# Transformer stack with recurrent mixer, attention and grouped mixture of experts

A Trainium2 kernel in Tile, and a series of changes to it. Each change is traced through the code, then its result is given.

The kernel runs `ffn`, `mixer` and `ffn` for each of two layers over 256 tokens of width 1024, then attention, a recurrence and a grouped mixture of experts. `Weights` loads fp32 blocks and `pump` splits each half, other than the `ada` and `pad` ones, into a high part on the scalar engine and a low remainder on the vector or GpSimd engine, and the weight matmuls add three of the four part products in one-bank PSUM tiles. Small jobs such as `setup` and `bias_rows` are generators queued on `bg`, which `tick` and `step` advance between matmul groups. In the last stage `mix_vec` forms the residual and its scaled copy, `route` picks groups and splits the copy into `h2s`, and `gather` and `scatter` move tokens through the experts. The framework tracks reads and writes of tiles and places the semaphores, while tags and their slot counts limit how many tiles live at once.

## The inputs

The reference program's inputs, by name, type and shape:

~~~text
x: float32 [1, 256, 1024]
w_in: float32 [2, 1024, 7168]
b_merge: float32 [2, 2048]
sc_w: float32 [2, 3, 1024]
rc_w: float32 [2, 4, 1024]
rc_b: float32 [2, 1024]
rg_w: float32 [2, 2, 4, 256, 256]
rg_b: float32 [2, 2, 1024]
a_param: float32 [2, 1024]
w_out_conv: float32 [2, 1024, 1024]
w_out_rnn: float32 [2, 1024, 1024]
w_o: float32 [2, 1024, 1024]
ffn_w1: float32 [2, 2, 1024, 5632]
ffn_w2: float32 [2, 2, 2816, 1024]
ln_g: float32 [2, 3, 1024]
ln_b: float32 [2, 3, 1024]
c_2: float32 [1, 1024]
w_ada_2: float32 [1, 1024, 6144]
b_ada_2: float32 [1, 6144]
norm1_g_2: float32 [1, 1024]
norm2_g_2: float32 [1, 1024]
w_in_2: float32 [1, 1024, 4168]
lb_logits_2: float32 [2, 512]
rec_out_g_2: float32 [1, 512]
q_norm_g_2: float32 [1, 64]
k_norm_g_2: float32 [1, 64]
idx_k_norm_g_2: float32 [1, 64]
idx_k_norm_b_2: float32 [1, 64]
attn_out_g_2: float32 [1, 512]
rel_bias_2: float32 [32, 8]
w_out_2: float32 [1, 1024, 1024]
w_rg_2: float32 [1, 1024, 4]
b_rg_2: float32 [1, 4]
w_re_2: float32 [1, 1024, 16]
b_re_2: float32 [1, 16]
w1_2: float32 [1, 16, 1024, 512]
w3_2: float32 [1, 16, 1024, 512]
w2_2: float32 [1, 16, 512, 1024]
~~~

## The kernel

This version passes the check below. Parts that the changes do not touch are left out, as marked.

~~~python
import math
from collections import deque
from contextlib import ExitStack
import concourse.bass as bass
import concourse.tile as tile
from concourse import mybir
from concourse._compat import with_exitstack
F32 = mybir.dt.float32
F32R = mybir.dt.float32r
I32 = mybir.dt.int32
U8 = mybir.dt.uint8
AF = mybir.ActivationFunctionType
ALU = mybir.AluOpType
AX = mybir.AxisListType
PSUM = bass.MemoryType.PSUM
D = 1024
S = 256
DEPTH = 2
DFF = 2816
NPAIR = DFF // 128
ALPHA = (2.0 * DEPTH) ** 0.25
LN_EPS = 1e-5
EPS = 1e-6
NRAW = 5
NSPLIT = 6
NSTAG = 5
OFF_B, OFF_C, OFF_V, OFF_XR, OFF_YR, OFF_G = 0, 1024, 2048, 3072, 4096, 5120
Z_RQ, Z_RF, Z_RI, Z_RG, Z_AQ, Z_AK, Z_AV, Z_IQ, Z_IK = 0, 512, 1024, 1536, 2048, 2560, 3072, 3584, 4096
ZSEQ = (Z_RF, Z_RQ, Z_IK, Z_IQ, Z_AK, Z_RG, Z_AV, Z_RI)
ATT_AT = Z_RI
PLAN = (
    "100 000 511 010 000 001 022 000 101 010 010 010 010 010 100 030 110 000 111 011 000 010 100 001 121 "
    "200 301 000 200 030 140 000 000 012 340 010 000 002 004 110 011 001 003 820 000 100 702 200 013 013 "
    "150 000 000 001 001 240 101 200 100 001 112 320 531 420 415 202 001 101 000 401 100 000 110"
).split()
POOL = "00101011001011000111100110100011100001"
LAG_V, LAG_P = 1, 3
LVS = 161
NW = 3
LVD = 215
BSD = 155
RGAP = 0
# ... lines 43 to 47 left out
V_BM, V_SC, V_RC, V_RCB, V_RGB, V_AP, V_LAYER = 0, 16, 40, 72, 80, 96, 104
V_BADA = 2 * V_LAYER
V_N1 = V_BADA + 48
V_N2 = V_N1 + 8
V_C = V_N2 + 8
V_LB = V_C + 8
NV = V_LB + 8
ADA = 16
GATES = (1, 1)
NLAST = 2
M_WORK, M_GP = 1.2, 2
L_EXP, L_SQ, L_ROOT, L_MUL, L_SCAN = 99, 0.6, 1.0, 2, 0.5
NSPARE = 2
NPRE0, NPRE, NPRE2 = 0, 3, 2
BACK0, TURN0 = 2, 1
TURN15 = 2
PIECES = ((0, 512), (512, 512))
NEG = -1.0e30
BUCKETS = (8, 12, 16, 23, 32, 46, 64, 91)
BIG = 99.0
R_QG, R_KG, R_IG, R_IB, R_AO, R_RO, R_BR, R_C, NROW = 0, 64, 128, 192, 256, 768, 1280, 1300, 2324
C_IOTA, C_LT, C_MASK, C_SCAN, C_W4, NCONST = 128, 256, 384, 1408, 1664, 1668
LEVELS = (1, 2, 4, 8, 16, 32, 64)
def ada_block(l, j, p):
    n = 2 * l + j
    return ADA * n + p - 6 if n < 3 and 6 <= p < 6 + ADA else None
# ... lines 74 to 124 left out
def moe_order():
    def first(e):
        return [("m1", e, q) for q in range(4)] + [("m3", e, q) for q in range(4)]
    order = first(0)
    for e in range(16):
        if e < 15:
            order.extend(first(e + 1))
        order.extend(("m2", e, q) for q in range(4))
    return order
class Weights:
    def __init__(self, tc, blocks, order, raw_pool, split_pool):
        self.nc = tc.nc
        self.gp = self.lo = 0
        self.blocks, self.order = blocks, order
        self.raw_pool, self.split_pool = raw_pool, split_pool
        self.nb = (len(order) + 1) // 2
        self.raw, self.split = {}, {}
        self.spare_pool, self.spare, self.nspare = None, set(), 0
        self.used = [0] * self.nb
        self.nload = self.nfree = self.nsplit = self.ntake = self.live = 0
    def load(self, n=NRAW, parts=1):
        while self.nload < self.nb:
            if self.nload - self.nfree - len(self.spare) < n:
                t = self.raw_pool.tile([128, 2048], F32, tag="raw", name="raw")
            elif len(self.spare) < self.nspare:
                t = self.spare_pool.tile([128, 2048], F32, tag="spare", bufs=self.nspare, name="spare")
# ... lines 151 to 165 left out
    def pump(self, n=1):
        while n > 0 and self.nsplit < len(self.order):
            h = self.nsplit
            kind = self.order[h][0]
            if kind in ("ada", "pad"):
                if kind == "pad":
                    self.use(h)
                self.nsplit += 1
                continue
            if self.live >= NSPLIT or h // 2 not in self.raw:
                return
            r = self.raw[h // 2][:, (h % 2) * 1024:(h % 2) * 1024 + 1024]
            t = self.split_pool.tile([128, 2, 1024], F32R, tag="split", name="split")
            self.nc.scalar.copy(t[:, 0], r)
            pool = self.gp and h % self.gp == 0
            if 0 < self.lo <= h < self.lo + len(POOL):
                pool = POOL[h - self.lo] == "1"
            eng = self.nc.gpsimd if pool else self.nc.vector
            eng.tensor_sub(t[:, 1], r, t[:, 0].bitcast(F32))
            self.split[h] = t
            self.use(h)
            self.nsplit += 1
            self.live += 1
            n -= 1
    def take(self, *key):
        if self.order[self.ntake][0] == "pad":
            self.ntake += 1
        h = self.ntake
        assert self.order[h] == key, (self.order[h], key)
        self.ntake += 1
        if key[0] == "ada":
            return self.raw[h // 2][:, (h % 2) * 1024:(h % 2) * 1024 + 1024]
        while h not in self.split:
            n = self.nsplit
            self.pump(1)
            assert self.nsplit > n, "weights run dry"
        return self.split.pop(h)
    def release(self, n=1):
        self.live -= n
    def release_raw(self):
        self.use(self.ntake - 1)
@with_exitstack
def kernel_body(ctx, tc, x, blocks, vecs, lnrows, consts, rows, bias_w, wr, out):
# ... lines 209 to 211 left out
    cpool = ctx.enter_context(tc.tile_pool(name="cpool", bufs=1))
    raw_pool = ctx.enter_context(tc.tile_pool(name="rawp", bufs=NRAW))
    split_pool = ctx.enter_context(tc.tile_pool(name="splitp", bufs=NSPLIT))
    apool = ctx.enter_context(tc.tile_pool(name="apool", bufs=1))
    W = Weights(tc, blocks, order, raw_pool, split_pool)
    bg, bg2, bg3, soon = deque(), deque(), deque(), deque()
    def slots(n):
        for _ in range(n):
            yield BIG
# ... lines 221 to 229 left out
    def tick():
        for q, n in zip((bg, bg2, bg3), next(turns, "111")):
            for _ in range(int(n)):
                if q and next(q[0], None) is None:
                    q.popleft()
    def spend():
        W.release(1)
        W.pump(1)
        tick()
    def flush():
        while bg or bg2 or bg3:
            step(0.01)
    def done(n=1, pump=None, work=None):
        W.release(n)
        W.pump(n if pump is None else pump)
        if soon:
            soon.popleft()()
        step(M_WORK if work is None else work)
    xres = apool.tile([128, 2, 1024], F32, name="xres")
    ident = cpool.tile([128, 128], F32, name="ident")
    vec = cpool.tile([128, NV], F32, name="vec")
    modc = cpool.tile([128, 48], F32, name="modc")
    lruc = cpool.tile([128, 2, 2, 8], F32, name="lruc")
    eps = cpool.tile([128, 2], F32, name="eps")
    tiny = cpool.tile([128, 1], F32, name="tiny")
# ... lines 255 to 264 left out
    p1 = s1.enter_context(tc.tile_pool(name="p1", bufs=1))
    acc_pool = ctx.enter_context(tc.tile_pool(name="accp", bufs=4, space=PSUM))
    mm_pool = ctx.enter_context(tc.tile_pool(name="mmp", bufs=2, space=PSUM))
    o_pool = ctx.enter_context(tc.tile_pool(name="op", bufs=2, space=PSUM))
    turn_ = [0, True]
    def o_tile(name="o"):
        return o_pool.tile([128, 512], F32, tag="o", name=name)
    def mm_tile():
        turn_[0] ^= 1
        if turn_[0] and turn_[1]:
            return o_tile("mmo")
        return mm_pool.tile([128, 512], F32, tag="mm", name="mm")
    def preload(func):
        nc.scalar.activation(tiny, eps[:, 0:1], func)
    def split_out(dst_hi, dst_lo, src):
        nc.scalar.copy(dst_hi, src)
        nc.vector.tensor_sub(dst_lo, src, dst_hi.bitcast(F32))
    def ws(ps, half, xT, mid=None):
        w = half.rearrange("p h (k c) -> p h k c", k=8)
        for k in range(8):
            nc.tensor.matmul(ps, w[:, 0, k], xT[:, 0, k], start=(k == 0), stop=False)
            nc.tensor.matmul(ps, w[:, 0, k], xT[:, 1, k], start=False, stop=False)
            nc.tensor.matmul(ps, w[:, 1, k], xT[:, 0, k], start=False, stop=(k == 7))
            if mid and k == 3:
                mid()
    def group(keys, xT, then=None, mid=None):
        ps = mm_tile()
        for q, key in enumerate(keys):
            half = W.take(*key)
            ws(ps[:, q * 256:q * 256 + 256], half, xT, mid)
            (then or done)()
        return ps
    def tz(ps, T, half, q, xT):
        w = half.rearrange("p h (k c) -> p h k c", k=2)
        for i, (hx, hw, kk) in enumerate(((0, 0, 0), (0, 0, 1), (0, 1, 0), (0, 1, 1), (1, 0, 0), (1, 0, 1))):
            nc.tensor.matmul(ps, xT[:, hx, 2 * q + kk, T * 128:T * 128 + 128], w[:, hw, kk], start=(q == 0 and i == 0),
                             stop=(q == 3 and i == 5))
    begun = []
    def begin(keys, xT, mid=None):
        ps = [mm_tile(), mm_tile()]
        halves = []
        for q in range(4):
            halves.append(W.take(*keys[q]))
            tz(ps[0], 0, halves[q], q, xT)
            if mid and q == 1:
                mid()
                for k in range(2):
                    tz(ps[1], 1, halves[k], k, xT)
            elif mid and q > 1:
                tz(ps[1], 1, halves[q], q, xT)
        begun.append((ps, halves, xT, mid))
    def finish(work=1.3, spend=None):
# ... lines 317 to 321 left out
        for q in range(4):
# ... lines 323 to 325 left out
            else:
                done(1, work=work)
    def ts(acc, T, half, act, first, last):
        a = act[:, :, T * 128:T * 128 + 128]
        for hx, hw in ((0, 0), (0, 1), (1, 0)):
            for n in range(2):
                nc.tensor.matmul(acc[T][n], a[:, hx], half[:, hw, n * 512:n * 512 + 512],
                                 start=(first and hx == 0 and hw == 0), stop=(last and hx == 1))
    def new_xT():
        return apool.tile([128, 2, 8, 256], F32R, tag="xT", name="xT")
    def to_xT(xT, src, T, new=mm_tile, mid=None):
        todo = []
        def after():
            while todo:
                lo, ptv, hi = todo.pop(0)
                nc.vector.tensor_sub(lo, ptv, hi.bitcast(F32))
        for j in range(2):
            pt = new()
            for i in range(4):
                nc.tensor.transpose(pt[:, i * 128:i * 128 + 128], src[:, (4 * j + i) * 128:(4 * j + i + 1) * 128], ident)
            ptv = pt.rearrange("p (k t) -> p k t", k=4)
            hi, lo = (xT[:, i, 4 * j:4 * j + 4, T * 128:T * 128 + 128] for i in range(2))
            nc.scalar.copy(hi, ptv)
            todo.append((lo, ptv, hi))
            if mid and j == 0:
                after()
                mid()
        return after
    def load_ln(to, i):
        g = p1.tile([128, 2, 1024], F32, tag="lng", name="lng")
        nc.gpsimd.dma_start(g, bass.AP(tensor=lnrows.tensor, offset=lnrows.offset + i * 2048,
                                       ap=[[0, 128], [1, 2048]]).rearrange("p (a d) -> p a d", a=2))
        to.append(g)
    def ln_vec(T, acc, to, mid=None):
        g = to[0]
        s = p1.tile([128, 1024], F32, tag="grp4", bufs=1, name="lns")
        st = p1.tile([128, 2, 6], F32, tag="lnst", bufs=2, name="lnst")
        mv = p1.tile([128, 4], F32, tag="lnmv", bufs=2, name="lnmv")
        for n in range(2):
            sl = slice(n * 512, n * 512 + 512)
            nc.vector.scalar_tensor_tensor(s[:, sl], xres[:, T, sl], ALPHA, acc[T][n], op0=ALU.mult, op1=ALU.add)
            nc.vector.bn_stats(st[:, n], s[:, sl])
            if n == 0 and mid:
                mid()
        nc.vector.bn_aggr(mv[:, 0:2], st)
        nc.scalar.activation(mv[:, 2:3], mv[:, 1:2], AF.Sqrt, bias=eps[:, 0:1], scale=1.0)
        nc.vector.reciprocal(mv[:, 3:4], mv[:, 2:3])
        for n in range(2):
            sl = slice(n * 512, n * 512 + 512)
            nc.vector.scalar_tensor_tensor(s[:, sl], s[:, sl], mv[:, 0:1], g[:, 0, sl], op0=ALU.subtract, op1=ALU.mult)
            nc.vector.scalar_tensor_tensor(xres[:, T, sl], s[:, sl], mv[:, 3:4], g[:, 1, sl], op0=ALU.mult, op1=ALU.add)
    def acc_tile():
        return acc_pool.tile([128, 512], F32, tag="acc", name="acc")
    def new_acc():
        return [[acc_tile() for _ in range(2)] for _ in range(2)]
    def tail(keys, acts, acc, vec_fn, tr_fn, xn=None, plan=None):
        halves = [W.take(*k) for k in keys]
        last = len(halves) - 1
        def sweep(T, i, n):
            a = acts[i][:, :, T * 128:T * 128 + 128]
            for hx, hw in ((0, 0), (0, 1), (1, 0)):
                nc.tensor.matmul(acc[T][n], a[:, hx], halves[i][:, hw, n * 512:n * 512 + 512], start=False,
                                 stop=(i == last and hx == 1))
        def spent(T, i):
            if T:
                done(1, pump=int(len(W.split) < (4 if plan else NPRE0)), work=0)
        def half_pass(T, mid=None, rest=None):
# ... lines 393 to 398 left out
            for n in range(2):
                for i in range(last - NLAST + 1, last + 1):
                    sweep(T, i, n)
                    if n:
                        spent(T, i)
                if mid and n == 0:
                    mid()
        preload(AF.Sqrt)
        half_pass(0)
        rest = vec_fn(0, None)
        W.gp = 1
        if plan:
            half_pass(1, None, rest)
            after = tr_fn(0, mm_tile)
# ... lines 413 to 417 left out
            rest()
        if plan:
            begin(plan, xn)
            W.gp = 0
            tr_fn(1, acc_tile)()
        else:
            tr_fn(1, mm_tile)
    def root(dst, ssum, scale):
        nc.scalar.activation(dst, ssum, AF.Sqrt, bias=eps[:, 1:2], scale=scale)
        nc.vector.reciprocal(dst, dst)
    def mod_row(dst, i):
        nc.gpsimd.dma_start(dst, bass.AP(tensor=mrow.tensor, offset=mrow.offset + i * 1024, ap=[[0, 128], [1, 1024]]))
    def rms_in(acc, g, xT):
        xn = {}
        def vec_fn(T, mid):
            ln_vec(T, acc, g, mid)
            t = p1.tile([128, 1024], F32, tag=("gely", "xc")[T], name="xn")
            def rest():
                ss = p1.tile([128, 4], F32, tag="lnmv2", bufs=2, name="ss")
                sq = p1.tile([128, 512], F32, tag="t512", bufs=3, name="sq")
# ... lines 438 to 449 left out
    def ffn(l, j, xT, last):
        acc = new_acc()
        hs = {}
        first = 2 * l + j
        g = []
        if first < 3:
            cb = p1.tile([128, 1024], F32, tag="gr", name="cb")
            junk = p1.tile([128, 1024], F32, tag="gi", name="junk")
        else:
            bg.append(modulation())
        def pair(p):
            turn = [0]
            def then():
                W.release()
                turn[0] += 1
                if turn[0] == 1:
                    W.pump(1)
                    if p == 2:
                        turn_early()
            ps = group([("w1", l, j, p, 0), ("w1", l, j, p, 1)], xT, then)
            sl = p1.tile([128, 512], F32, tag="t512", bufs=3, name="sl")
            nc.scalar.activation(sl[:, 0:256], ps[:, 0:256], AF.Silu)
            h32 = p1.tile([128, 256], F32, tag="t256", bufs=4, name="h32")
            nc.vector.scalar_tensor_tensor(h32, ps[:, 256:512], 0.5, sl[:, 0:256], op0=ALU.mult, op1=ALU.mult)
            W.pump(1)
            ht = p1.tile([128, 2, 256], F32R, tag="h2k", bufs=8, name="ht")
            split_out(ht[:, 0], ht[:, 1], h32)
            hs[p] = ht
            c = ada_block(l, j, p)
            if c is not None:
                if p == 6:
                    nc.scalar.activation(cb, cb, AF.Silu)
                w = W.take("ada", c)
                nc.vector.scalar_tensor_tensor(junk, w, 1.0, cb, op0=ALU.mult, op1=ALU.mult, accum_out=modc[:, c:c + 1])
                W.release_raw()
            step(1.2)
# ... lines 486 to 488 left out
        def early(T):
            sl = p1.tile([128, 512], F32, tag="t512", bufs=3, name="sl")
            nc.scalar.activation(sl[:, 0:256], eb[T][:, 0:256], AF.Silu)
            nc.vector.scalar_tensor_tensor(sl[:, 256:512], eb[T][:, 256:512], 0.5, sl[:, 0:256], op0=ALU.mult, op1=ALU.mult)
            sls[T] = sl
        def turn_early():
            pt = mm_tile()
            for T in range(2):
                for q in range(2):
                    o = q * 256 + T * 128
                    nc.tensor.transpose(pt[:, o:o + 128], sls[T][:, 256 + q * 128:384 + q * 128], ident)
            for q in range(2):
                ht = p1.tile([128, 2, 256], F32R, tag="h2k", bufs=8, name="ht")
                split_out(ht[:, 0], ht[:, 1], pt[:, q * 256:q * 256 + 256])
                hs[q] = ht
        early(0)
        finish(work=0)
        early(1)
        W.pump(4)
        for p in range(2, NPAIR):
            pair(p)
            if p == 3:
                load_ln(g, 3 * l + 2 * j)
                if first < 3:
                    nc.gpsimd.dma_start(cb, bass.AP(tensor=rows.tensor, offset=rows.offset + R_C, ap=[[0, 128], [1, 1024]]))
            if 2 <= p <= NPAIR - NSTAG + 1:
                h = W.take("w2", l, j, p - 2)
                for T in range(2):
                    ts(acc, T, h, hs[p - 2], p == 2, False)
                done(1)
        flush()
# ... lines 520 to 528 left out
    def mixer(l, xT):
        v0 = l * V_LAYER
        def col(o):
            return vec[:, v0 + o:v0 + o + 1]
        def early():
            eb = begun[0][0]
            ev = []
            def out(T):
                t = p1.tile([128, 512], F32, tag="t512", bufs=3, name="ev")
                nc.scalar.copy(t, eb[T])
                ev.append(t)
            out(0)
            finish()
            out(1)
            pts = [mm_tile(), mm_tile()]
            for T in range(2):
                for i in range(4):
                    o = (i % 2) * 256 + T * 128
                    nc.tensor.transpose(pts[i // 2][:, o:o + 128], ev[T][:, i * 128:i * 128 + 128], ident)
            return pts
        W.gp = M_GP
        za = p1.tile([128, 2, 8, 256], F32R, tag="za", name="za")
        hg = p1.tile([128, 2, 8, 256], F32R, tag="hg", name="hg")
        for grp in range(2):
            b = 4 * grp
            gely = p1.tile([128, 4, 256], F32, tag="gely", name="gely")
            xc = p1.tile([128, 4, 256], F32, tag="xc", name="xc")
            gi = p1.tile([128, 4, 256], F32, tag="gi", name="gi")
            gr = p1.tile([128, 4, 256], F32, tag="gr", name="gr")
            aa = p1.tile([128, 4, 256], F32, tag="grp4", name="aa")
            xch = {}
            for i in (0, 2):
# ... lines 561 to 567 left out
                for q in range(2):
                    xp = p1.tile([128, 260], F32, tag="xp", bufs=2, name="xp")
# ... lines 570 to 572 left out
                for q in range(2):
# ... lines 574 to 578 left out
                    xh = p1.tile([128, 2, 256], F32R, tag="h2k", bufs=8, name="xch")
# ... lines 580 to 600 left out
            def lru(grp=grp, b=b, gely=gely, xc=xc, gi=gi, gr=gr, aa=aa):
# ... lines 602 to 609 left out
                for f in (0, 2):
                    a2 = p1.tile([128, 512], F32, tag="t512", bufs=3, name="a2")
# ... lines 612 to 631 left out
            for i in (0, 2):
                pcs = []
                for q in range(2):
# ... lines 635 to 642 left out
                    cs = p1.tile([128, 256], F32, tag="t256", bufs=4, name="cs")
                    nc.scalar.copy(cs, ps[:, 0:256])
                    pc = p1.tile([128, 260], F32, tag="xp", bufs=2, name="pc")
                    nc.vector.memset(pc[:, 0:2], 0.0)
                    nc.vector.tensor_mul(pc[:, 2:258], ps[:, 256:512], cs)
                    cv = p1.tile([128, 256], F32, tag="t256", bufs=4, name="cv")
# ... lines 649 to 671 left out
        def merge(i):
# ... lines 673 to 676 left out
            m2 = p1.tile([128, 512], F32, tag="t512", bufs=3, name="m2")
            nc.vector.tensor_mul(m2, ps, gs)
            m1 = p1.tile([128, 256], F32, tag="t256", bufs=4, name="m1")
            nc.vector.tensor_add(m1, m2[:, 0:256], m2[:, 256:512])
            mt = p1.tile([128, 2, 256], F32R, tag="h2k", bufs=8, name="mt")
            split_out(mt[:, 0], mt[:, 1], m1)
            ms[i] = mt
        for i in range(8):
            ps = group([("in", l, OFF_G, 8 * q + i) for q in range(2)], xT)
            gs = p1.tile([128, 512], F32, tag="gs", bufs=2, name="gs")
# ... lines 687 to 709 left out
    def setup():
        z = p1.tile([128, 6, 16], F32, name="sp")
        zv = [z[:, i] for i in range(6)]
        for l in range(2):
            nc.vector.tensor_scalar(z[:, 0, 8 * l:8 * l + 8], vec[:, l * V_LAYER + V_AP:l * V_LAYER + V_AP + 8],
                                    -1.0, None, op0=ALU.mult)
        nc.scalar.activation(zv[1], zv[0], AF.Abs)
        nc.scalar.activation(zv[1], zv[1], AF.Exp, scale=-1.0)
        nc.vector.tensor_scalar(zv[2], zv[1], 2.0, None, op0=ALU.add)
        nc.vector.reciprocal(zv[2], zv[2])
        nc.vector.tensor_mul(zv[1], zv[1], zv[2])
        nc.vector.tensor_mul(zv[2], zv[1], zv[1])
        n = 9
        nc.vector.tensor_scalar(zv[3], zv[2], 1.0 / (2 * n + 1), 1.0 / (2 * n - 1), op0=ALU.mult, op1=ALU.add)
        yield 0.6
        for k in range(n - 2, -1, -1):
            nc.vector.tensor_mul(zv[3], zv[3], zv[2])
            nc.vector.tensor_scalar(zv[3], zv[3], 1.0 / (2 * k + 1), None, op0=ALU.add)
        yield 1.2
        nc.vector.tensor_mul(zv[3], zv[3], zv[1])
        nc.vector.tensor_scalar(zv[0], zv[0], 0.0, None, op0=ALU.max)
        nc.vector.scalar_tensor_tensor(zv[3], zv[3], 2.0, zv[0], op0=ALU.mult, op1=ALU.add)
        for l in range(2):
            nc.vector.tensor_scalar(lruc[:, l, 0], z[:, 3, 8 * l:8 * l + 8], -8.0, None, op0=ALU.mult)
            nc.vector.tensor_scalar(lruc[:, l, 1], z[:, 3, 8 * l:8 * l + 8], 8.0, None, op0=ALU.mult)
        yield 0.5
# ... lines 736 to 738 left out
    wrs = cpool.tile([128, 8, 20], F32, name="wrs")
    brow = cpool.tile([128, 20], F32, name="brow")
    def modulation():
# ... lines 742 to 749 left out
        mr = p1.tile([128, 512], F32, tag="t512", bufs=3, name="mr")
# ... lines 751 to 753 left out
        for tag, i in (("gi", 1), ("gr", 0)):
            t = p1.tile([128, 1024], F32, tag=tag, name="norm1")
# ... lines 756 to 764 left out
    def bias_rows():
        bw = p1.tile([128, 512], F32, tag="t512", bufs=3, name="bw")
        ext_s = p1.tile([128, 512], F32, tag="t512", bufs=3, name="ext_s")
        relb = p1.tile([32, 8], F32, name="relb")
        nc.gpsimd.dma_start(bw[0:32], bias_w[:, 0:512])
        nc.gpsimd.dma_start(relb, bias_w[:, 512:520])
        yield BIG
        ps = mm_tile()
        nc.tensor.matmul(ps[0:8, :], relb, bw[0:32], start=True, stop=True)
        nc.scalar.copy(ext_s[0:8], ps[0:8, :])
        nc.gpsimd.dma_start(bass.AP(tensor=scr.tensor, offset=scr.offset, ap=[[512, 8], [4096, 128], [1, 512]]),
                            ext_s[0:8, None, :].to_broadcast([8, 128, 512]))
        yield 0.1
    xT = new_xT()
    to_xT(xT, xres[:, 0], 0, mid=lambda: W.pump(1))()
    W.pump(1)
    begin([("e1", 0, 0, q) for q in range(4)], xT, lambda: (to_xT(xT, xres[:, 1], 1, acc_tile)(), W.pump(4)))
    nc.scalar.dma_start(vec, vecs)
    bg.append(setup())
    bg.append(bias_rows())
    for l in range(DEPTH):
        for part in range(3):
            if part == 1:
                xT = mixer(l, xT)
            else:
                xT = ffn(l, part // 2, xT, l == 1 and part == 2)
    s1.close()
    s2 = ExitStack()
    p2 = s2.enter_context(tc.tile_pool(name="p2", bufs=1, reuse_waits="tile"))
    def t4(shape, dt=F32, name="t4"):
        return p2.tile(shape, dt, tag="t4", bufs=4, name=name)
    def t2(name="t2"):
        return p2.tile([128, 512], F32, tag="t2", bufs=4, name=name)
    mraw = t4([128, 1024], name="mraw")
    nc.gpsimd.dma_start(mraw, consts[:, C_MASK:C_MASK + 1024])
    scan1 = p2.tile([128, 128], F32, name="scan1")
    nc.gpsimd.dma_start(scan1, consts[:, C_SCAN:C_SCAN + 128])
    row = p2.tile([128, 256], F32, name="row")
    nc.gpsimd.dma_start(row, bass.AP(tensor=rows.tensor, offset=rows.offset, ap=[[0, 128], [1, 256]]))
    mask = p2.tile([128, 8, 128], U8, name="mask")
    lbc = p2.tile([128, 6, 4], F32, name="lbc")
    qs = p2.tile([128, 4, 256], F32, name="qs")
    ks = p2.tile([128, 4, 256], F32, name="ks")
    bs = p2.tile([128, 4, 256], F32, name="bs")
    kd = [p2.tile([128, 4, 256], F32, tag=f"kd{i}", name=f"kd{i}") for i in range(2)]
    qd = [p2.tile([128, 4, 256], F32, name=f"qd{i}") for i in range(2)]
    atT = p2.tile([128, 2, 4, 128], F32, name="atT")
    a01 = p2.tile([128, 4, 128], F32, name="a01")
    vv = p2.tile([128, 2, 512], F32, name="vv")
    gate = p2.tile([128, 2, 512], F32, name="gate")
    av = p2.tile([128, 2, 512], F32, name="av")
    qT = p2.tile([128, 4, 256], F32, name="qT")
    kT = p2.tile([128, 4, 256], F32, name="kT")
    idx = p2.tile([128, 384], F32, name="idx")
    ikT = p2.tile([128, 256], F32, name="ikT")
    iw = p2.tile([128, 2, 8], F32, name="iw")
    gqk = p2.tile([128, 64], F32, name="gqk")
    def row_tile(o):
        r = t2("rowt")
        nc.gpsimd.dma_start(r, bass.AP(tensor=rows.tensor, offset=rows.offset + o, ap=[[0, 128], [1, 512]]))
        return r
    def prepare():
# ... lines 827 to 841 left out
        yield 1.2
    def transposes(dst, src, n):
        for i in range(n):
            nc.tensor.transpose(dst[:, i * 128:i * 128 + 128], src[:, i * 128:i * 128 + 128], ident)
    def index_keys(ikw):
# ... lines 847 to 849 left out
        st = p2.tile([128, 2, 6], F32, name="ist")
        mv = p2.tile([128, 2, 4], F32, name="imv")
# ... lines 852 to 870 left out
    def index_scores(iq):
# ... lines 872 to 892 left out
        mx = p2.tile([128, 2, 8], F32, name="mx")
# ... lines 894 to 912 left out
    def flat(t):
        return t.rearrange("p h t -> p (h t)")
# ... lines 915 to 922 left out
    def across():
        K, Q = kd[1], qd[1]
# ... lines 925 to 938 left out
        def halves(t):
            v = flat(t).rearrange("p (n w) -> p n w", w=2 * m)
            return v[:, :, 0:m], v[:, :, m:2 * m]
# ... lines 942 to 975 left out
    def square_sums(src, ss, H):
        sq = t2("sq")
        nc.scalar.activation(sq, src, AF.Square)
        nc.vector.tensor_reduce(ss, sq.rearrange("p (h d) -> p h d", h=H), axis=AX.X, op=ALU.add)
    def by_head(t, H):
        return t.rearrange("p (h d) -> p h d", h=H)
    def recurrence(mix):
        rs = t4([128, 2, 512], name="rs")
        ss = p2.tile([128, 2, 4], F32, name="ss4")
# ... lines 985 to 1014 left out
    def qk_norm(aq, ak):
        ss = p2.tile([128, 4, 8], F32, name="ss32")
# ... lines 1017 to 1031 left out
    def attention(mix, oa):
        sums = p2.tile([128, 16], F32, name="sums")
        mxs = p2.tile([128, 16], F32, name="mxs")
# ... lines 1035 to 1041 left out
        def bias(h):
            b = braw[h // 4][:, h % 4]
            bm = p2.tile([128, 384], F32, tag="bm", bufs=2, name="bm")
# ... lines 1045 to 1049 left out
        def ring(tag, h):
            if h % 4 < 2:
                return p2.tile([128, 384], F32, tag=tag, bufs=2, name=tag)
            if h % 4 == 2:
                rings[tag] = p2.tile([128, 4, 256], F32, tag="kd0" if tag == "lg" else "kd1", name=tag).rearrange("p h t -> p (h t)")
            o = 384 * (h % 4 - 2)
            return rings[tag][:, o:o + 384]
        def logits(h):
            p0 = 64 * (h % 2)
            ps = mm_tile()
            for T, o, nk in ((0, 0, 128), (1, 128, 256)):
                nc.tensor.matmul(ps[:, o:o + nk], qT[p0:p0 + 64, h // 2, T * 128:T * 128 + 128], kT[p0:p0 + 64, h // 2, 0:nk],
                                 start=True, stop=True)
            lg = ring("lg", h)
            nc.vector.scalar_tensor_tensor(lg, ps[:, 0:384], 0.125, bts.pop(h), op0=ALU.mult, op1=ALU.add)
            for T, o, nk in ((0, 0, 128), (1, 128, 256)):
                m = mxs[:, 2 * h + T:2 * h + T + 1]
                nc.vector.tensor_reduce(m, lg[:, o:o + nk], axis=AX.X, op=ALU.max, negate=True)
                nc.scalar.activation(lg[:, o:o + nk], lg[:, o:o + nk], AF.Exp, bias=m, scale=1.0,
                                     accum_out=sums[:, 2 * h + T:2 * h + T + 1])
            lgs[h] = lg
# ... lines 1071 to 1076 left out
        def products(h, pT):
            sl = slice(h * 64, h * 64 + 64)
            nc.tensor.matmul(oa[0][:, sl], pT[:, 0:128], av[:, 0, sl], start=True, stop=True)
            nc.tensor.matmul(oa[1][:, sl], pT[:, 128:256], av[:, 0, sl], start=True, stop=False)
            nc.tensor.matmul(oa[1][:, sl], pT[:, 256:384], av[:, 1, sl], start=False, stop=True)
# ... lines 1082 to 1107 left out
        ss = p2.tile([128, 2, 8], F32, name="ss16")
# ... lines 1109 to 1119 left out
        while not mix:
            yield BIG
        mixT = mix[0]
        for T in range(2):
            pt = mm_tile()
            transposes(pt, at[:, T], 4)
            sl = slice(T * 128, T * 128 + 128)
            split_out(mixT[:, 0, 4:8, sl], mixT[:, 1, 4:8, sl], by_head(pt, 4))
            yield 0.6
    W.gp = 0
    W.lo = W.nsplit
    def pair_ws(off, i):
        return group([("zw", off, i + q) for q in range(2)], xT, spend, tick)
    def z_ts(off):
        acc = [acc_tile() for _ in range(2)]
        for q in range(4):
            half = W.take("zt", off, q)
            for T in range(2):
                tz(acc[T], T, half, q, xT)
                if T == 0:
                    tick()
            spend()
        return acc
# ... lines 1143 to 1207 left out
    p3 = s3.enter_context(tc.tile_pool(name="p3", bufs=1, reuse_waits="tile"))
    g1b = p3.tile([128, 1024], F32, tag="yg", bufs=2, name="g1b")
    a2b = p3.tile([128, 1024], F32, tag="yg", bufs=2, name="a2b")
    sh2b = p3.tile([128, 2, 1024], F32, tag="yh", name="sh2b")[:, 0]
    g2b = p3.tile([128, 1024], F32, name="g2b")
    kc3 = p3.tile([128, 256], F32, name="kc3")
    w4 = p3.tile([128, 4], F32, name="w4")
    ones = p3.tile([128, 128], F32, name="ones")
    h2s = p3.tile([128, 2, 2, 1024], F32R, name="h2s")
    lg = p3.tile([128, 2, 20], F32, name="rlg")
    rt = p3.tile([128, 40, 4], F32, name="rt")
    goh = p3.tile([128, 2, 4], F32, name="goh")
    cb = p3.tile([128, 2, 4], F32, name="cb")
    pos = p3.tile([128, 2, 4], F32, name="pos")
    over = p3.tile([128, 1], I32, name="over")
    Ps = p3.tile([128, 2, 4, 128], F32R, name="Ps")
    PTs = p3.tile([128, 4, 2, 128], F32R, name="PTs")
    cs = p3.tile([128, 4, 4], F32, name="cs")
# ... lines 1226 to 1233 left out
    rms = p3.tile([128, 2, 2], F32, name="rms")
    hh = [p3.tile([128, 2, 1024], F32, tag="xg", bufs=2, name="hh") for _ in range(2)]
    def mix_vec(T, mid):
        h2 = hh[T][:, 0]
        for n in range(2):
            sl = slice(n * 512, n * 512 + 512)
            t = p3.tile([128, 512], F32, tag="sl", bufs=2, name="mx")
            nc.vector.tensor_mul(t, acc[T][n], g1b[:, sl])
            nc.vector.tensor_add(xres[:, T, sl], xres[:, T, sl], t)
            nc.scalar.activation(h2[:, sl], xres[:, T, sl], AF.Square, accum_out=rms[:, T, n:n + 1])
            if n:
                nc.vector.tensor_add(rms[:, T, 0:1], rms[:, T, 0:1], rms[:, T, 1:2])
                root(rms[:, T, 1:2], rms[:, T, 0:1], 1.0 / D)
            if T:
                turn_x(T, n)
                logits(n)
        nc.vector.scalar_tensor_tensor(h2, xres[:, T], rms[:, T, 1:2], a2b, op0=ALU.mult, op1=ALU.mult)
        if T == 0:
            nc.gpsimd.tensor_add(h2, h2, sh2b)
    slot = [0]
    def r4():
        slot[0] += 1
        return rt[:, slot[0] - 1]
    rank = o_tile("rank")
    def turn_x(T, j):
        pt = mm_tile()
        transposes(pt, xres[:, T, j * 512:j * 512 + 512], 4)
        nc.scalar.copy(hh[T][:, 1, j * 512:j * 512 + 512], pt)
    lps = {}
    def logits(T):
        lps[T] = mm_tile()
        for k in range(8):
            nc.tensor.matmul(lps[T][:, 0:20], hh[T][:, 1, k * 128:k * 128 + 128], wrs[:, k], start=(k == 0), stop=(k == 7))
    def both(n=4):
        slot[0] += 2
        return rt[:, slot[0] - 2:slot[0], 0:n]
    def spread(v, n=4):
        return v.to_broadcast([128, 2, n])
# ... lines 1272 to 1280 left out
    def best_group():
        for T in range(2):
            nc.vector.scalar_tensor_tensor(lg[:, T], lps[T][:, 0:20], rms[:, T, 1:2], brow, op0=ALU.mult, op1=ALU.add)
        gmax.append(first_of_both(lg[:, :, 0:4], goh))
        nc.tensor.matmul(rank[:, 0:4], lt, goh[:, 0], start=True, stop=True)
        nc.tensor.matmul(rank[:, 4:8], ones, goh[:, 0], start=True, stop=False)
        nc.tensor.matmul(rank[:, 4:8], lt, goh[:, 1], start=False, stop=True)
    def place(g):
        for T in range(2):
            nc.vector.tensor_scalar(Ps[:, T, g], iota, pos[:, T, g:g + 1], None, op0=ALU.is_equal)
    def route(T, new):
        if T == 0:
            turn_x(0, 0)
            turn_x(0, 1)
            nc.scalar.copy(h2s[:, 0, 0], hh[0][:, 0])
            nc.gpsimd.tensor_sub(h2s[:, 0, 1], hh[0][:, 0], h2s[:, 0, 0].bitcast(F32))
            return
        W.pump(NPRE)
        best_group()
        for n in range(2):
            sl = slice(n * 512, n * 512 + 512)
            nc.vector.tensor_add(hh[1][:, 0, sl], hh[1][:, 0, sl], sh2b[:, sl])
            nc.scalar.copy(h2s[:, 1, 0, sl], hh[1][:, 0, sl])
        nc.vector.tensor_tensor(pos.rearrange("p t g -> p (t g)"), rank[:, 0:8], goh.rearrange("p t g -> p (t g)"), op=ALU.mult)
        place(0)
        for n in range(2):
            sl = slice(n * 512, n * 512 + 512)
            nc.vector.tensor_sub(h2s[:, 1, 1, sl], hh[1][:, 0, sl], h2s[:, 1, 0, sl].bitcast(F32))
        W.pump(NPRE2)
    def weigh():
        ge, es, o1, o2, e2, w = (both() for _ in range(6))
        nc.vector.tensor_tensor(ge, lg[:, :, 0:4], spread(gmax[0]), op=ALU.subtract)
        nc.scalar.activation(ge, ge, AF.Exp)
        pr = p3.tile([128, 2, 4, 4], F32, name="pr")
        nc.vector.tensor_tensor(pr, lg[:, :, 4:20].rearrange("p t (g j) -> p t g j", g=4),
                                goh[:, :, :, None].to_broadcast([128, 2, 4, 4]), op=ALU.mult)
        nc.vector.tensor_reduce(es, pr.rearrange("p t g j -> p t j g"), axis=AX.X, op=ALU.add)
        yield 0.6
        m1 = first_of_both(es, o1)
        yield 0.6
        nc.vector.scalar_tensor_tensor(e2, o1, NEG, es, op0=ALU.mult, op1=ALU.add)
        m2 = first_of_both(e2, o2)
        yield 0.6
        nc.vector.tensor_sub(w[:, :, 0:1], m2, m1)
        nc.scalar.activation(w[:, :, 0:1], w[:, :, 0:1], AF.Exp)
        nc.vector.tensor_reduce(w[:, :, 1:2], ge, axis=AX.X, op=ALU.add)
        nc.vector.scalar_tensor_tensor(w[:, :, 2:3], w[:, :, 0:1], 1.0, w[:, :, 1:2], op0=ALU.add, op1=ALU.mult)
        nc.vector.reciprocal(w[:, :, 2:3], w[:, :, 2:3])
        nc.vector.tensor_tensor(o2, o2, spread(w[:, :, 0:1]), op=ALU.mult)
        nc.vector.tensor_add(o1, o1, o2)
        nc.vector.tensor_tensor(cb, o1, spread(w[:, :, 2:3]), op=ALU.mult)
        yield 0.6
# ... lines 1333 to 1335 left out
    def count():
        nc.tensor.matmul(rank[:, 8:12], ones, goh[:, 0], start=True, stop=False)
        nc.tensor.matmul(rank[:, 8:12], ones, goh[:, 1], start=False, stop=True)
        cnt = r4()
        nc.vector.tensor_reduce(cnt[:, 0:1], rank[:, 8:12], axis=AX.X, op=ALU.max)
        nc.vector.tensor_scalar(over, cnt[:, 0:1], 128.0, None, op0=ALU.is_gt)
    def place_back(g):
# ... lines 1343 to 1345 left out
        for T in range(2):
            nc.tensor.matmul(pt[:, 256:260], Ps[:, T, g].bitcast(F32), cb[:, T], start=(T == 0), stop=(T == 1))
        nc.scalar.copy(cs[:, g], pt[:, 256:260])
        nc.scalar.copy(PTs[:, g], pt[:, 0:256].rearrange("p (t s) -> p t s", t=2))
    def experts(W, start, first):
        xgs, hes, hts, ys = {}, {}, {}, {}
        gxs = {}
        def gather(g):
            gx = p3.tile([128, 1024], F32, tag="yg", bufs=2, name="gx")
            pts = [mm_tile(), mm_tile()]
            for n in range(2):
                for T in range(2):
                    for i in range(2):
                        nc.tensor.matmul(pts[n], Ps[:, T, g], h2s[:, T, i, n * 512:n * 512 + 512],
                                         start=(T == 0 and i == 0), stop=(T == 1 and i == 1))
            for n in range(2):
                nc.scalar.copy(gx[:, n * 512:n * 512 + 512], pts[n])
            gxs[g] = gx
        def turn_gathered(g):
            gx = gxs.pop(g)
            xg = p3.tile([128, 2, 8, 128], F32R, tag="xg", bufs=2, name="xg")
# ... lines 1367 to 1371 left out
        def up(e):
            g = e // 4
            for w in ("m1", "m3"):
                ps = acc_pool.tile([128, 512], F32, tag="acc", name="hp")
# ... lines 1376 to 1391 left out
                if w == "m1":
                    s = p3.tile([128, 512], F32, tag="sl", bufs=2, name="sl")
# ... lines 1394 to 1401 left out
        def weighted(e, ps, s):
            he = p3.tile([128, 512], F32, tag="he", bufs=1, name="he")
            nc.vector.scalar_tensor_tensor(he, ps, cs[:, e // 4, e % 4:e % 4 + 1], s, op0=ALU.mult, op1=ALU.mult)
            hes[e] = he
        def turn(e):
# ... lines 1407 to 1409 left out
            ht = p3.tile([128, 2, 4, 128], F32R, tag="ht", bufs=2, name="ht")
# ... lines 1411 to 1438 left out
        def scatter(g):
            yg = p3.tile([128, 1024], F32, tag="yg", bufs=2, name="ygs")
            yh = p3.tile([128, 2, 1024], F32R, tag="yh", name="yh")
            for n in range(2):
                sl = slice(n * 512, n * 512 + 512)
                nc.vector.tensor_mul(yg[:, sl], ys[g][n], g2b[:, sl])
                split_out(yh[:, 0, sl], yh[:, 1, sl], yg[:, sl])
                yield BIG
            yield BIG
            yield BIG
            for T in range(2):
                for n in range(2):
                    sl = slice(n * 512, n * 512 + 512)
                    pt = acc_tile()
                    nc.tensor.matmul(pt, PTs[:, g, T], yh[:, 0, sl], start=True, stop=False)
                    nc.tensor.matmul(pt, PTs[:, g, T], yh[:, 1, sl], start=False, stop=True)
                    nc.vector.tensor_add(xres[:, T, sl], xres[:, T, sl], pt)
                    yield 0.6
        last = {}
        def weigh_last(g, i):
            o, w = PIECES[i]
            if i == 0:
                last["y"] = p3.tile([128, 1024], F32, tag="yg", bufs=2, name="ygs")
                last["h"] = p3.tile([128, 2, 1024], F32R, tag="yh", name="yhs")
# ... lines 1463 to 1478 left out
        for e in range(16):
# ... lines 1480 to 1487 left out
            if e:
                down(e - 1)
                if e % 4 == 0:
                    bg.append(scatter(e // 4 - 1))
        flush()
        down(15)
    def late():
        count()
        for g in range(1, 4):
            place(g)
    def early():
        bg.append(weigh())
    W.gp = 3
    experts(W, early, late)
    flag = nc.values_load(over[0:1, 0:1], min_val=0, max_val=1)
    with tc.If(flag > 0):
        first = len(order) - len(moe_order())
        W2 = Weights(tc, blocks[first // 2:], moe_order(), raw_pool, split_pool)
        W2.load()
        W2.pump(NSPLIT)
        W = W2
        nc.vector.tensor_scalar(pos, pos, -128.0, None, op0=ALU.add)
# ... lines 1510 to 1514 left out
    def ws(w, c0):
        return w[:, c0:c0 + 128].reshape(8, 128, 128).transpose(1, 0, 2).reshape(128, 1024)
# ... lines 1517 to 1586 left out
def columns(v):
    return v.reshape(-1, 128).T
# ... lines 1589 to 1611 left out
def kernel(**inputs):
# ... lines 1613 to 1619 left out
    args = [nc.dram_tensor(k, v.shape, _mybir.dt.from_np(v.dtype), kind="ExternalInput").ap() for k, v in arrays.items()]
    args.append(nc.dram_tensor("out_0_dram", (1, S, D), F32, kind="ExternalOutput").ap())
# ... lines 1622 to 1626 left out
~~~

## The check

Each version is built for the chip and then run in the instruction-level simulator with its race detector on. The run must end, and the outputs must be finite and agree with the reference within bounds. A version can fail by a data race (a PSUM bank conflict among them), a semaphore race, a deadlock, NaN or inf, wrong values, a read of memory that it has not written, or a refusal by the build. The simulator fills memory that was never written with NaN and refuses most reads of bytes that still belong to an earlier tile. Tile gives a tile its slot at its first write; tiles of one tag take their slots in the order in which the code first writes them, while other ready work may be reordered; a deadlock over slots is found when the kernel is built.

## Change 1, to the kernel above

~~~diff
--- before.py
+++ after.py
@@ -781,7 +781,6 @@
     begin([("e1", 0, 0, q) for q in range(4)], xT, lambda: (to_xT(xT, xres[:, 1], 1, acc_tile)(), W.pump(4)))
     nc.scalar.dma_start(vec, vecs)
     bg.append(setup())
-    bg.append(bias_rows())
     for l in range(DEPTH):
         for part in range(3):
             if part == 1:
@@ -1126,8 +1125,6 @@
             sl = slice(T * 128, T * 128 + 128)
             split_out(mixT[:, 0, 4:8, sl], mixT[:, 1, 4:8, sl], by_head(pt, 4))
             yield 0.6
-    W.gp = 0
-    W.lo = W.nsplit
     def pair_ws(off, i):
         return group([("zw", off, i + q) for q in range(2)], xT, spend, tick)
     def z_ts(off):
@@ -1240,7 +1237,8 @@
             t = p3.tile([128, 512], F32, tag="sl", bufs=2, name="mx")
             nc.vector.tensor_mul(t, acc[T][n], g1b[:, sl])
             nc.vector.tensor_add(xres[:, T, sl], xres[:, T, sl], t)
-            nc.scalar.activation(h2[:, sl], xres[:, T, sl], AF.Square, accum_out=rms[:, T, n:n + 1])
+            nc.scalar.activation(t, xres[:, T, sl], AF.Square, accum_out=rms[:, T, n:n + 1])
+            nc.vector.tensor_mul(h2[:, sl], xres[:, T, sl], a2b[:, sl])
             if n:
                 nc.vector.tensor_add(rms[:, T, 0:1], rms[:, T, 0:1], rms[:, T, 1:2])
                 root(rms[:, T, 1:2], rms[:, T, 0:1], 1.0 / D)
~~~

The change stops queueing bias_rows(), removes the W.gp and W.lo assignments before pair_ws, and makes mix_vec put its squares into t and a product of xres and a2b into h2. Two things are to be checked: whether h2 holds xres scaled by rms and a2b when mix_vec ends, and whether scr is written before attention's bias rows are read from it.

In `mix_vec` the tile `t` has been consumed by `nc.vector.tensor_add(xres[:, T, sl], xres[:, T, sl], t)` before the squares go into it, and `accum_out` still fills `rms`. The products with `a2b` fill `h2[:, sl]`. After both trips of `n` the kept line `nc.vector.scalar_tensor_tensor(h2, xres[:, T], rms[:, T, 1:2], a2b, op0=ALU.mult, op1=ALU.mult)` rewrites all 1024 columns from `xres`, so `h2` ends scaled by `rms` and `a2b`. In the printed code `W.gp` and `W.lo` only select which engine does the subtraction in `pump`.

`bias_rows` contains `yield`, so its body runs only when a queued generator is advanced. The deleted `bg.append(bias_rows())` created and queued it; `flush` drains only what the queues hold. Gone with it are the matmul of `relb` with `bw`, the copy into `ext_s`, and the DMA that fills 8 x 128 x 512 elements at `scr.offset`.

No other printed line writes `scr`, so attention's bias rows, whose fetch is among the lines left out, come from `scr` with its initial fill. The simulator fills unwritten memory with NaN, so the fetch itself meets nothing but NaN.

Verdict: it produces NaN or inf.

Result: the version produced NaN or inf.

~~~text
NonfiniteError: scr_108 has 131072 nan elements, 100%
~~~

## Change 2, to the kernel above

~~~diff
--- before.py
+++ after.py
@@ -1240,16 +1240,19 @@
             t = p3.tile([128, 512], F32, tag="sl", bufs=2, name="mx")
             nc.vector.tensor_mul(t, acc[T][n], g1b[:, sl])
             nc.vector.tensor_add(xres[:, T, sl], xres[:, T, sl], t)
-            nc.scalar.activation(h2[:, sl], xres[:, T, sl], AF.Square, accum_out=rms[:, T, n:n + 1])
+            nc.scalar.activation(t, xres[:, T, sl], AF.Square, accum_out=rms[:, T, n:n + 1])
+            nc.vector.tensor_mul(h2[:, sl], xres[:, T, sl], a2b[:, sl])
             if n:
                 nc.vector.tensor_add(rms[:, T, 0:1], rms[:, T, 0:1], rms[:, T, 1:2])
                 root(rms[:, T, 1:2], rms[:, T, 0:1], 1.0 / D)
             if T:
                 turn_x(T, n)
                 logits(n)
-        nc.vector.scalar_tensor_tensor(h2, xres[:, T], rms[:, T, 1:2], a2b, op0=ALU.mult, op1=ALU.mult)
-        if T == 0:
-            nc.gpsimd.tensor_add(h2, h2, sh2b)
+        for n in range(2):
+            sl = slice(n * 512, n * 512 + 512)
+            nc.vector.scalar_tensor_tensor(h2[:, sl], h2[:, sl], rms[:, T, 1:2], sh2b[:, sl], op0=ALU.mult, op1=ALU.add)
+            if T:
+                nc.scalar.copy(h2s[:, 1, 0, sl], h2[:, sl])
     slot = [0]
     def r4():
         slot[0] += 1
@@ -1290,17 +1293,12 @@
             nc.vector.tensor_scalar(Ps[:, T, g], iota, pos[:, T, g:g + 1], None, op0=ALU.is_equal)
     def route(T, new):
         if T == 0:
+            nc.scalar.copy(h2s[:, 0, 0], hh[0][:, 0])
             turn_x(0, 0)
             turn_x(0, 1)
-            nc.scalar.copy(h2s[:, 0, 0], hh[0][:, 0])
-            nc.gpsimd.tensor_sub(h2s[:, 0, 1], hh[0][:, 0], h2s[:, 0, 0].bitcast(F32))
             return
-        W.pump(NPRE)
         best_group()
-        for n in range(2):
-            sl = slice(n * 512, n * 512 + 512)
-            nc.vector.tensor_add(hh[1][:, 0, sl], hh[1][:, 0, sl], sh2b[:, sl])
-            nc.scalar.copy(h2s[:, 1, 0, sl], hh[1][:, 0, sl])
+        nc.vector.tensor_sub(h2s[:, 0, 1], hh[0][:, 0], h2s[:, 0, 0].bitcast(F32))
         nc.vector.tensor_tensor(pos.rearrange("p t g -> p (t g)"), rank[:, 0:8], goh.rearrange("p t g -> p (t g)"), op=ALU.mult)
         place(0)
         for n in range(2):
~~~

The change forms h2 in mix_vec as xres times a2b, then scales by rms and adds sh2b for both T, moves the h2s writes accordingly, and drops W.pump(NPRE). Two things are to be checked: whether h2 receives a2b, rms and sh2b exactly once for each T, and whether all four parts of h2s are written from final h2 values before gather reads them.

`nc.vector.tensor_mul(h2[:, sl], xres[:, T, sl], a2b[:, sl])` runs for `n` = 0 and 1 and fills 2 x 512 columns, while the squares go to `t` after its last use. The old full-width multiplication by `a2b` is deleted, and so are both old additions of `sh2b`, one in `mix_vec` and one in `route`. The new loop follows `root`, which leaves the factor in `rms[:, T, 1:2]`; it multiplies and adds `sh2b` once per half and per `T`. Each factor enters once.

`h2s` has four parts. `mix_vec(1)` copies `[1, 0]` after each half is shifted. `route(0)` copies `[0, 0]` from the shifted `hh[0][:, 0]`. `route(1)` forms `[0, 1]` and `[1, 1]` as remainders. Its `best_group` reads `lps[1]`, which `mix_vec(1)` sets, so `[1, 0]` exists by then. `experts`, which holds `gather`, is entered below, and tracked dependencies order its matmuls after these writes.

Without `W.pump(NPRE)`, `take` still calls `pump` for any half it finds missing, and with fewer halves split early `live` is no nearer to `NSPLIT`.

Verdict: it passes the check.

Result: the version passed the check.

## Change 3, on top of change 2

~~~diff
--- before.py
+++ after.py
@@ -287,6 +287,18 @@
             nc.tensor.matmul(ps, w[:, 1, k], xT[:, 0, k], start=False, stop=(k == 7))
             if mid and k == 3:
                 mid()
+    def wide(key, xT):
+        half, ps = W.take(*key), mm_tile()
+        w = half.rearrange("p h (k c) -> p h k c", k=8)
+        both = ps.rearrange("p (h t) -> p h t", h=2)
+        for i in range(8):
+            k = 7 - i
+            nc.tensor.matmul(both, w[:, 0, k], xT[:, :, k], start=(i == 0), stop=False)
+            nc.tensor.matmul(ps[:, 256:512], w[:, 1, k], xT[:, 0, k], start=False, stop=(i == 7))
+        return ps
+    def join(dst, ps):
+        nc.scalar.copy(dst, ps[:, 256:512])
+        nc.vector.tensor_add(dst, ps[:, 0:256], dst)
     def group(keys, xT, then=None, mid=None):
         ps = mm_tile()
         for q, key in enumerate(keys):
@@ -332,7 +344,7 @@
                 nc.tensor.matmul(acc[T][n], a[:, hx], half[:, hw, n * 512:n * 512 + 512],
                                  start=(first and hx == 0 and hw == 0), stop=(last and hx == 1))
     def new_xT():
-        return apool.tile([128, 2, 8, 256], F32R, tag="xT", name="xT")
+        return apool.tile([128, 8, 2, 256], F32R, tag="xT", name="xT").rearrange("p k h t -> p h k t")
     def to_xT(xT, src, T, new=mm_tile, mid=None):
         todo = []
         def after():
@@ -351,9 +363,9 @@
                 after()
                 mid()
         return after
-    def load_ln(to, i):
+    def load_ln(to, i, queue=None):
         g = p1.tile([128, 2, 1024], F32, tag="lng", name="lng")
-        nc.gpsimd.dma_start(g, bass.AP(tensor=lnrows.tensor, offset=lnrows.offset + i * 2048,
+        (queue or nc.gpsimd).dma_start(g, bass.AP(tensor=lnrows.tensor, offset=lnrows.offset + i * 2048,
                                        ap=[[0, 128], [1, 2048]]).rearrange("p (a d) -> p a d", a=2))
         to.append(g)
     def ln_vec(T, acc, to, mid=None):
@@ -464,13 +476,17 @@
                 turn[0] += 1
                 if turn[0] == 1:
                     W.pump(1)
-                    if p == 2:
-                        turn_early()
-            ps = group([("w1", l, j, p, 0), ("w1", l, j, p, 1)], xT, then)
             sl = p1.tile([128, 512], F32, tag="t512", bufs=3, name="sl")
-            nc.scalar.activation(sl[:, 0:256], ps[:, 0:256], AF.Silu)
+            for q in range(2):
+                ps = wide(("w1", l, j, p, q), xT)
+                if p == 2 and q == 0:
+                    turn_early()
+                join(sl[:, q * 256:q * 256 + 256], ps)
+                if q == 0:
+                    nc.scalar.activation(sl[:, 0:256], sl[:, 0:256], AF.Silu)
+                then()
             h32 = p1.tile([128, 256], F32, tag="t256", bufs=4, name="h32")
-            nc.vector.scalar_tensor_tensor(h32, ps[:, 256:512], 0.5, sl[:, 0:256], op0=ALU.mult, op1=ALU.mult)
+            nc.vector.scalar_tensor_tensor(h32, sl[:, 256:512], 0.5, sl[:, 0:256], op0=ALU.mult, op1=ALU.mult)
             W.pump(1)
             ht = p1.tile([128, 2, 256], F32R, tag="h2k", bufs=8, name="ht")
             split_out(ht[:, 0], ht[:, 1], h32)
@@ -508,9 +524,10 @@
         for p in range(2, NPAIR):
             pair(p)
             if p == 3:
-                load_ln(g, 3 * l + 2 * j)
+                queue = nc.gpsimd if first else nc.scalar
+                load_ln(g, 3 * l + 2 * j, queue)
                 if first < 3:
-                    nc.gpsimd.dma_start(cb, bass.AP(tensor=rows.tensor, offset=rows.offset + R_C, ap=[[0, 128], [1, 1024]]))
+                    queue.dma_start(cb, bass.AP(tensor=rows.tensor, offset=rows.offset + R_C, ap=[[0, 128], [1, 1024]]))
             if 2 <= p <= NPAIR - NSTAG + 1:
                 h = W.take("w2", l, j, p - 2)
                 for T in range(2):
@@ -546,7 +563,6 @@
                     o = (i % 2) * 256 + T * 128
                     nc.tensor.transpose(pts[i // 2][:, o:o + 128], ev[T][:, i * 128:i * 128 + 128], ident)
             return pts
-        W.gp = M_GP
         za = p1.tile([128, 2, 8, 256], F32R, tag="za", name="za")
         hg = p1.tile([128, 2, 8, 256], F32R, tag="hg", name="hg")
         for grp in range(2):
@@ -1240,8 +1256,7 @@
             t = p3.tile([128, 512], F32, tag="sl", bufs=2, name="mx")
             nc.vector.tensor_mul(t, acc[T][n], g1b[:, sl])
             nc.vector.tensor_add(xres[:, T, sl], xres[:, T, sl], t)
-            nc.scalar.activation(t, xres[:, T, sl], AF.Square, accum_out=rms[:, T, n:n + 1])
-            nc.vector.tensor_mul(h2[:, sl], xres[:, T, sl], a2b[:, sl])
+            nc.scalar.activation(h2[:, sl], xres[:, T, sl], AF.Square, accum_out=rms[:, T, n:n + 1])
             if n:
                 nc.vector.tensor_add(rms[:, T, 0:1], rms[:, T, 0:1], rms[:, T, 1:2])
                 root(rms[:, T, 1:2], rms[:, T, 0:1], 1.0 / D)
@@ -1304,7 +1319,7 @@
         for n in range(2):
             sl = slice(n * 512, n * 512 + 512)
             nc.vector.tensor_sub(h2s[:, 1, 1, sl], hh[1][:, 0, sl], h2s[:, 1, 0, sl].bitcast(F32))
-        W.pump(NPRE2)
+        W.pump(NPRE)
     def weigh():
         ge, es, o1, o2, e2, w = (both() for _ in range(6))
         nc.vector.tensor_tensor(ge, lg[:, :, 0:4], spread(gmax[0]), op=ALU.subtract)
~~~

The change computes w1 halves with wide and join over a re-laid xT, moves some loads to the scalar queue, drops W.gp = M_GP, pumps NPRE in route, and writes mix_vec's squares to h2. Two things are to be checked: whether wide leaves complete sums in both halves of ps, and whether h2 holds xres times a2b when mix_vec applies rms and sh2b.

`wide` issues 16 matmuls into one 512-column bank. The first, with `start=(i == 0)`, covers all 512 columns and overwrites them; the other 15 add. Columns 0:256 collect 8 products of high weights and high `xT`; columns 256:512 collect 8 of high weights with low `xT` and 8 of low weights with high `xT`. The left half never gets a `stop` of its own, but the last matmul into the bank has one, and the Trainium skill's page "PSUM — Partial Sum Buffer" states that `last_mm` has no observable effect on hardware. `new_xT` moves the bytes and keeps the index order, so `join` adds complete sums.

`mix_vec` now sends the squares to `h2[:, sl]`, and the line multiplying `xres` by `a2b` into `h2` is deleted. The version it starts from goes on with `nc.vector.scalar_tensor_tensor(h2[:, sl], h2[:, sl], rms[:, T, 1:2], sh2b[:, sl], op0=ALU.mult, op1=ALU.add)`. That line reads the squares, for both `T` and both halves.

`h2` becomes the square of `xres` times `rms` plus `sh2b`: the sign is lost and `a2b` is absent. `mix_vec` and `route` split this into `h2s`, `gather` feeds it to the experts, and `scatter` adds their finite but wrong results to `xres`.

Verdict: it gives wrong values.

Result: the version gave wrong values.

~~~text
output 0 (1, 256, 1024): relative error 2.446e+00 (under 2e-2 is asked for); farthest at (0, 222, 130): 466.0549011230469 for -62.68349075317383
~~~

## Change 4, to the kernel above

~~~diff
--- before.py
+++ after.py
@@ -287,6 +287,16 @@
             nc.tensor.matmul(ps, w[:, 1, k], xT[:, 0, k], start=False, stop=(k == 7))
             if mid and k == 3:
                 mid()
+    def ws_wide(ps, half, xT):
+        w = half.rearrange("p h (k c) -> p h k c", k=8)
+        wide = ps.rearrange("p (h t) -> p h t", h=2)
+        for k in range(8):
+            nc.tensor.matmul(wide, w[:, 0, k], xT[:, :, k], start=(k == 0), stop=False)
+            nc.tensor.matmul(ps[:, 0:256], w[:, 1, k], xT[:, 0, k], start=False, stop=(k == 7))
+    def join(dst, ps):
+        t = p1.tile([128, 256], F32, tag="t256", bufs=4, name="part")
+        nc.scalar.copy(t, ps[:, 256:512])
+        nc.vector.tensor_add(dst, ps[:, 0:256], t)
     def group(keys, xT, then=None, mid=None):
         ps = mm_tile()
         for q, key in enumerate(keys):
@@ -466,11 +476,16 @@
                     W.pump(1)
                     if p == 2:
                         turn_early()
-            ps = group([("w1", l, j, p, 0), ("w1", l, j, p, 1)], xT, then)
             sl = p1.tile([128, 512], F32, tag="t512", bufs=3, name="sl")
-            nc.scalar.activation(sl[:, 0:256], ps[:, 0:256], AF.Silu)
+            for q in range(2):
+                ps = mm_tile()
+                ws_wide(ps, W.take("w1", l, j, p, q), xT)
+                join(sl[:, q * 256:q * 256 + 256], ps)
+                if q == 0:
+                    nc.scalar.activation(sl[:, 0:256], sl[:, 0:256], AF.Silu)
+                then()
             h32 = p1.tile([128, 256], F32, tag="t256", bufs=4, name="h32")
-            nc.vector.scalar_tensor_tensor(h32, ps[:, 256:512], 0.5, sl[:, 0:256], op0=ALU.mult, op1=ALU.mult)
+            nc.vector.scalar_tensor_tensor(h32, sl[:, 256:512], 0.5, sl[:, 0:256], op0=ALU.mult, op1=ALU.mult)
             W.pump(1)
             ht = p1.tile([128, 2, 256], F32R, tag="h2k", bufs=8, name="ht")
             split_out(ht[:, 0], ht[:, 1], h32)
@@ -1290,23 +1305,18 @@
             nc.vector.tensor_scalar(Ps[:, T, g], iota, pos[:, T, g:g + 1], None, op0=ALU.is_equal)
     def route(T, new):
         if T == 0:
+            nc.scalar.copy(h2s[:, 0, 0], hh[0][:, 0])
             turn_x(0, 0)
             turn_x(0, 1)
-            nc.scalar.copy(h2s[:, 0, 0], hh[0][:, 0])
-            nc.gpsimd.tensor_sub(h2s[:, 0, 1], hh[0][:, 0], h2s[:, 0, 0].bitcast(F32))
             return
-        W.pump(NPRE)
         best_group()
-        for n in range(2):
-            sl = slice(n * 512, n * 512 + 512)
-            nc.vector.tensor_add(hh[1][:, 0, sl], hh[1][:, 0, sl], sh2b[:, sl])
-            nc.scalar.copy(h2s[:, 1, 0, sl], hh[1][:, 0, sl])
+        nc.vector.tensor_sub(h2s[:, 0, 1], hh[0][:, 0], h2s[:, 0, 0].bitcast(F32))
         nc.vector.tensor_tensor(pos.rearrange("p t g -> p (t g)"), rank[:, 0:8], goh.rearrange("p t g -> p (t g)"), op=ALU.mult)
         place(0)
         for n in range(2):
             sl = slice(n * 512, n * 512 + 512)
             nc.vector.tensor_sub(h2s[:, 1, 1, sl], hh[1][:, 0, sl], h2s[:, 1, 0, sl].bitcast(F32))
-        W.pump(NPRE2)
+        W.pump(NPRE)
     def weigh():
         ge, es, o1, o2, e2, w = (both() for _ in range(6))
         nc.vector.tensor_tensor(ge, lg[:, :, 0:4], spread(gmax[0]), op=ALU.subtract)
@@ -1353,9 +1363,9 @@
         def gather(g):
             gx = p3.tile([128, 1024], F32, tag="yg", bufs=2, name="gx")
             pts = [mm_tile(), mm_tile()]
-            for n in range(2):
-                for T in range(2):
-                    for i in range(2):
+            for T in range(2):
+                for i in range(2):
+                    for n in range(2):
                         nc.tensor.matmul(pts[n], Ps[:, T, g], h2s[:, T, i, n * 512:n * 512 + 512],
                                          start=(T == 0 and i == 0), stop=(T == 1 and i == 1))
             for n in range(2):
@@ -1497,7 +1507,6 @@
             place(g)
     def early():
         bg.append(weigh())
-    W.gp = 3
     experts(W, early, late)
     flag = nc.values_load(over[0:1, 0:1], min_val=0, max_val=1)
     with tc.If(flag > 0):
~~~

The change computes w1 halves with ws_wide and join, removes route's sh2b addition and h2s copy for T = 1, moves a subtraction to nc.vector, reorders gather's matmuls, and alters pumping and W.gp. Two things are to be checked: whether h2s[:, 1, 0] is written from shifted hh[1] before it is read, and whether ws_wide leaves complete sums in ps.

The second trip of `route` held `nc.scalar.copy(h2s[:, 1, 0, sl], hh[1][:, 0, sl])`, which filled the high part for `T` = 1; the diff deletes it. `route` still writes `[0, 0]`, `[0, 1]` and `[1, 1]`, and `mix_vec` writes `hh`, not `h2s`. Yet `nc.vector.tensor_sub(h2s[:, 1, 1, sl], hh[1][:, 0, sl], h2s[:, 1, 0, sl].bitcast(F32))` stays and reads `[1, 0]`. `h2s` belongs to `p3`, a pool opened after the `p2` tiles. Nothing has written this part for `h2s`, so its bytes still belong to whatever earlier tiles held that space, and the simulator refuses the read. A chip would take the stale bytes as the high part.

A second fault lies beside it: `mix_vec` adds `sh2b` only when `T == 0`, and the deleted loop added it for `T` = 1. That would show only in the output values, so the refused read comes first.

`ws_wide` starts all 512 columns at `k == 0`. Eight high-weight products reach both halves, and eight low-weight products reach `ps[:, 0:256]`. Both sums are complete when `join` reads them, so this place holds.

Verdict: it reads memory that it has not written, or goes out of bounds.

Result: the version read memory that it had not written, or went out of bounds.

~~~text
RuntimeError: Attempt to read data for sbuf tensor h2s_13489 (id: 1501) accessed memory that's potentially conflicting with
  - bs_12129 (line 823, id: 1369)
  - lg_13302 (line 1069, id: 1477)
~~~
